# Transformer layer: windowed, stick-breaking and memory attention, then SwiGLU feed-forward

A Trainium2 kernel in Tile, and a series of changes to it. Each change is traced through the code, then its result is given.

The kernel computes one layer for 512 tokens of width 2048, splitting each fp32 operand into a high and a low part so that `mm3` forms a product from three TensorE matmuls. A pipelined plan interleaves `Stick` and `Window` attention steps with projection work; after it come the output projection, cross-attention to a memory, a SwiGLU feed-forward and three layer norms. SBUF pools share slots by tag (`x0`, `x1`, `m`, `t0`, `t2`, `t3`, `g`), and PSUM has the tags `z` and `lin` with two slots each and `tr` and `av` with one each. The scheduler derives waits from tile accesses, while `manual_schedule` keeps TensorE and the SP DMA queue in written order. Weights are staged through pool `pw` by `stage`, which `next_unit` calls ahead of use, and `Side` spreads normalisation and transposes between matmul groups.

## The kernel

This version passes the check below.

~~~python
from contextlib import ExitStack
import numpy as np
import concourse.bass as bass
import concourse.tile as tile
from concourse import mybir
from concourse._compat import with_exitstack
F32 = mybir.dt.float32
F32R = mybir.dt.float32r
AF = mybir.ActivationFunctionType
ALU = mybir.AluOpType
AX = mybir.AxisListType
P = 128
S = 512
D = 2048
NCH = D // P
NT = S // P
M = 256
FF = 5632
NFT = FF // P
ALPHA = 2.0 ** 0.25
LN_EPS = 1e-5
RMS_EPS = 1e-6
MEM_SCALE = 512.0 ** -0.5
FF_CHUNKS = [6, 6, 5, 3, 2]
LAG = 2
SIDE = 2
SIDE2 = 2
SIDE3 = 2
AHEAD = 2
HALVED = 2
def a_head(j, half):
    return 4 * (2 * (j // 4) + half) + j % 4
@with_exitstack
def layer(ctx, tc, io, out):
    nc = tc.nc
    ctx.enter_context(nc.allow_non_contiguous_dma(reason="layout"))
    ctx.enter_context(tc.manual_schedule(engines={mybir.EngineType.PE, mybir.EngineType.SP}))
    PS = bass.MemoryType.PSUM
    const = ctx.enter_context(tc.tile_pool(name="const", bufs=1))
    px = ctx.enter_context(tc.tile_pool(name="px", bufs=4))
    pm = ctx.enter_context(tc.tile_pool(name="pm", bufs=14))
    pt = ctx.enter_context(tc.tile_pool(name="pt", bufs=2))
    pg = ctx.enter_context(tc.tile_pool(name="pg", bufs=4))
    pw = ctx.enter_context(tc.tile_pool(name="pw", bufs=3))
    sm = ctx.enter_context(tc.tile_pool(name="sm", bufs=2))
    ps = ctx.enter_context(tc.tile_pool(name="ps", bufs=1, space=PS))
    dram = ctx.enter_context(tc.tile_pool(name="dram", bufs=1, space=bass.MemoryType.DRAM))
    def xtile(half, shape, name, dt=F32R):
        return px.tile(shape, dt, tag=f"x{half}", name=name)
    def mtile(shape, name, dt=F32R):
        return pm.tile(shape, dt, tag="m", name=name)
    def ttile(role, shape, name, dt=F32):
        return pt.tile(shape, dt, tag=f"t{role}", name=name)
    def gtile(shape, name, dt=F32):
        return pg.tile(shape, dt, tag="g", name=name)
    def otile(name):
        return sm.tile([P, 512], F32, tag="o", name=name, bufs=4)
    def f32(ap):
        return ap.bitcast(F32)
    def ps_z(name):
        return ps.tile([P, 2, 512], F32, tag="z", name=name, bufs=2)
    def ps_lin(name):
        return ps.tile([P, 512], F32, tag="lin", name=name, bufs=2)
    def ps_tr(name):
        return ps.tile([P, 512], F32, tag="tr", name=name)
    def ps_av(name):
        return ps.tile([P, 512], F32, tag="av", name=name)
    def four_banks(i, name):
        if i % 2 == 0:
            a, b = ps_z(f"{name}a"), ps_z(f"{name}b")
            return [a[:, 0], b[:, 0], a[:, 1], b[:, 1]]
        return [ps_lin(f"{name}a"), ps_lin(f"{name}b"), ps_tr(f"{name}c"), ps_av(f"{name}d")]
    def split(hi, lo, src):
        nc.scalar.copy(hi, src)
        return nc.vector.tensor_tensor(lo, src, f32(hi), op=ALU.subtract)
    def urgent(f, *args, **kw):
        with tc.high_priority():
            f(*args, **kw)
    def stage(src, name, parts=1):
        st = pw.tile([P, 1024], F32, tag="ws", name=f"{name}s")
        for i in range(parts):
            sl = cs(i, 1024 // parts)
            nc.sync.dma_start(st[:, sl], src[:, sl])
        return st
    def unit(src, name, parts=1):
        st = stage(src, name, parts)
        hi = pw.tile([P, 1024], F32R, tag="wh", name=f"{name}h")
        lo = pw.tile([P, 1024], F32R, tag="wl", name=f"{name}l")
        for i in range(parts):
            sl = cs(i, 1024 // parts)
            latest[0] = split(hi[:, sl], lo[:, sl], st[:, sl]).ins
        return hi, lo
    latest = [None]
    def mm3(acc, lhs, rhs, first, last):
        lh, ll = lhs
        rh, rl = rhs
        nc.tensor.matmul(acc, lh, rh, start=first, stop=False)
        nc.tensor.matmul(acc, lh, rl, start=False, stop=False)
        nc.tensor.matmul(acc, ll, rh, start=False, stop=last)
    def both(operands):
        heads = [operands(h, cs(h, 64)) for h in range(2)]
        for i, j in ((0, 0), (0, 1), (1, 0)):
            for acc, lhs, rhs in heads:
                nc.tensor.matmul(acc, lhs[i], rhs[j], start=(i, j) == (0, 0), stop=i == 1)
    def at(pair, *idx):
        return pair[0][idx], pair[1][idx]
    ALL = slice(None)
    def cs(i, w):
        return slice(i * w, (i + 1) * w)
    nc.scalar.preload_act_table_set("natural_log_exp_and_others")
    ident = const.tile([P, P], F32, name="ident")
    dmt = const.tile([P, 2, 256], F32, name="dmt")
    bd = const.tile([P, P], F32R, name="bd")
    nsink = const.tile([P, 16], F32, name="nsink")
    gq = const.tile([P, 16], F32, name="gq")
    ones = const.tile([P, 1], F32, name="ones")
    nc.gpsimd.memset(ones, 1.0)
    def load_consts():
        bdf = otile("bdf")[:, :P]
        snk = otile("snk")[:, :16]
        nc.sync.dma_start(ident, io["ident"])
        nc.sync.dma_start(dmt, io["dmt"])
        nc.sync.dma_start(bdf, io["bd"])
        nc.vector.tensor_copy(bd, bdf)
        nc.sync.dma_start(snk, io["sinks"].partition_broadcast(P))
        nc.vector.tensor_scalar_mul(nsink, snk, -1.0)
        nc.sync.dma_start(gq, io["g_mix"])
    xh = [xtile(i // 2, [P, 4, 512], f"xh{i}") for i in range(4)]
    xl = [xtile(i // 2, [P, 4, 512], f"xl{i}") for i in range(4)]
    def xc(c):
        return xh[c // 4][:, c % 4], xl[c // 4][:, c % 4]
    vb = [(mtile([P, 1024], f"vbh{t}"), mtile([P, 1024], f"vbl{t}")) for t in range(NT)]
    va = (mtile([P, NT, 256], "vah"), mtile([P, NT, 256], "val"))
    for nb in range(2):
        acc = four_banks(nb, f"v{nb}")
        for u in range(8):
            parts = 2 if nb == 0 and u == 0 else 1
            if nb == 0:
                st = stage(io["xT"][u], f"x{u}", parts).rearrange("p (c n) -> p c n", c=2)
                for c in range(2):
                    h, l = xc(2 * u + c)
                    split(h, l, st[:, c])
            w = unit(io["w_vb"][nb, u], f"wvb{nb}_{u}", parts)
            for c in range(2):
                for t in range(NT):
                    mm3(acc[t], at(xc(2 * u + c), ALL, cs(t, P)), at(w, ALL, cs(c, 512)),
                        u == 0 and c == 0, u == 7 and c == 1)
        for t in range(NT):
            split(vb[t][0][:, cs(nb, 512)], vb[t][1][:, cs(nb, 512)], acc[t])
    load_consts()
    acc = four_banks(0, "va")
    for u in range(4):
        w = unit(io["w_va"][u], f"wva{u}")
        for c in range(4):
            for t in range(NT):
                mm3(acc[t][:, :256], at(xc(4 * u + c), ALL, cs(t, P)), at(w, ALL, cs(c, 256)),
                    u == 0 and c == 0, u == 3 and c == 3)
    for t in range(NT):
        split(va[0][:, t], va[1][:, t], acc[t][:, :256])
    proj = {}
    def project(key, src, scale):
        name = key[0] + str(key[1])
        acc = ps_lin(f"pj{name}")
        for u in range(2):
            w = unit(src[u], f"w{name}_{u}")
            for c in range(8):
                mm3(acc, at(w, ALL, cs(c, P)), xc(8 * u + c), u == 0 and c == 0, u == 1 and c == 7)
                if c < 7 or u < 1:
                    yield
        hl = gtile([P, 2, 512], name, F32R)
        if scale == 1.0:
            urgent(split, hl[:, 0], hl[:, 1], acc)
        else:
            urgent(nc.scalar.activation, hl[:, 0], acc, AF.Copy, scale=scale)
            urgent(nc.vector.scalar_tensor_tensor, hl[:, 1], acc, scale, f32(hl[:, 0]), op0=ALU.mult, op1=ALU.subtract)
        proj[key] = (hl[:, 0], hl[:, 1])
        yield
    mem = {}
    def load_mem():
        mh = [xtile(0, [P, 8, M], f"mh{i}") for i in range(2)]
        ml = [xtile(0, [P, 8, M], f"ml{i}") for i in range(2)]
        for u in range(4):
            st = stage(io["memT"][u], f"mem{u}").rearrange("p (c n) -> p c n", c=4)
            sl = slice((u % 2) * 4, (u % 2) * 4 + 4)
            split(mh[u // 2][:, sl], ml[u // 2][:, sl], st)
        mem["c"] = lambda c: (mh[c // 8][:, c % 8], ml[c // 8][:, c % 8])
    def mem_project(src, name, dst):
        mc = mem["c"]
        for o in range(16):
            acc = ps_lin(f"{name}p{o}")
            for u in range(2):
                w = unit(src[o, u], f"w{name}{o}_{u}")
                for c in range(8):
                    mm3(acc[:, :M], at(w, ALL, cs(c, P)), mc(8 * u + c), u == 0 and c == 0, u == 1 and c == 7)
                    if c % 2 == 1 and (c < 7 or u < 1):
                        yield
            urgent(split, *dst(o), acc[:, :M])
            yield
    def mem_values():
        load_mem()
        th = [xtile(1, [P, 8, M], f"mvh{i}") for i in range(2)]
        tl = [xtile(1, [P, 8, M], f"mvl{i}") for i in range(2)]
        mem["v"] = lambda c: (th[c // 8][:, c % 8], tl[c // 8][:, c % 8])
        yield from mem_project(io["w_mv"], "mv", mem["v"])
    mix_d = dram.tile([8, P, 1024], F32, name="mix_d")
    class Head:
        def __init__(self, i):
            self.i = i
            self.o = None
        def take(self, av, st):
            if self.o is None:
                self.o = otile(f"o{self.i}")
            oo = self.o[:, cs(st, 256)].rearrange("p (b n) -> p b n", b=2)
            a3 = av.rearrange("p (b n) -> p b n", b=2)
            nc.scalar.copy(oo[0:64], a3[0:64, :, 0:128])
            nc.vector.tensor_copy(oo[64:128], a3[64:128, :, 128:256])
            if st == 1:
                o, i = self.o, self.i
                self.v, self.r = otile(f"v{i}"), otile(f"r{i}")
                self.sq = mtile([P, 2, 512], f"sq{i}")
                nc.scalar.activation(self.sq[:, 0], o, AF.Square)
                nc.vector.tensor_tensor(self.v, o, o, op=ALU.mult)
                nc.vector.tensor_tensor(self.sq[:, 1], self.v, f32(self.sq[:, 0]), op=ALU.subtract)
        def norm(self):
            o, i, v, r, sq = self.o, self.i, self.v, self.r, self.sq
            ms = ps_tr(f"ms{i}")
            nc.tensor.matmul(ms, bd, sq[:, 0], start=True, stop=False)
            nc.tensor.matmul(ms, bd, sq[:, 1], start=False, stop=True)
            urgent(nc.vector.tensor_scalar_add, v, ms, RMS_EPS)
            nc.scalar.activation(r, v, AF.Ln)
            nc.scalar.activation(r, r, AF.Exp, scale=-0.5)
            nc.vector.tensor_tensor(v, v, r, op=ALU.mult)
            nc.vector.tensor_tensor(v, v, r, op=ALU.mult)
            nc.vector.tensor_scalar(v, v, -0.5, 1.5, op0=ALU.mult, op1=ALU.add)
            nc.vector.tensor_tensor(r, r, v, op=ALU.mult)
            nc.vector.scalar_tensor_tensor(o, o, gq[:, i:i + 1], r, op0=ALU.mult, op1=ALU.mult)
            nc.gpsimd.dma_start(mix_d[i // 2][:, cs(i % 2, 512)], o)
    class Stick:
        def __init__(self, p, n, head, avs):
            self.p, self.n, self.head, self.avs = p, n, head, avs
            self.needs = [("kb", p), ("qb", p)]
        def scores(self):
            p, n = self.p, self.n
            q, k = proj["qb", p], proj["kb", p]
            nk = (n + 1) * P
            z = ps_z(f"zb{p}_{n}")
            both(lambda h, r: (z[:, h, :nk], at(q, r, cs(n, P)), at(k, r, slice(0, nk))))
            zz = z[:, :, :nk]
            dg = cs(n, P)
            nlt = ttile(0, [P, 2, 512], f"nl{p}_{n}")
            nl = nlt[:, :, :nk]
            a = mtile([P, 2, 512], f"a{p}_{n}", F32)
            nc.scalar.activation(nl, zz, AF.Abs)
            nc.scalar.activation(nl, nl, AF.Exp, scale=-1.0)
            nc.scalar.activation(nl, nl, AF.Ln, bias=1.0)
            nc.vector.scalar_tensor_tensor(nl, zz, 0.0, nl, op0=ALU.max, op1=ALU.add)
            nc.gpsimd.affine_select(out=nlt[:, :, dg], in_=nlt[:, :, dg], compare_op=ALU.is_gt, fill=0.0,
                                    base=0, channel_multiplier=1, pattern=[[0, 2], [-1, P]])
            for h in range(2):
                nc.vector.tensor_tensor_scan(a[:, h, :nk][:, ::-1], ones.to_broadcast([P, nk]),
                                             nlt[:, h, :nk][:, ::-1], 0.0, op0=ALU.mult, op1=ALU.add)
            nc.vector.tensor_tensor(a[:, :, :nk], zz, a[:, :, :nk], op=ALU.subtract)
            nc.scalar.activation(a[:, :, :nk], a[:, :, :nk], AF.Exp)
            nc.gpsimd.affine_select(out=a[:, :, dg], in_=a[:, :, dg], compare_op=ALU.is_gt, fill=0.0,
                                    base=0, channel_multiplier=1, pattern=[[0, 2], [-1, P]])
            self.a = a
        def parts(self):
            p, n = self.p, self.n
            def turn(kk):
                if kk == 0:
                    self.pth = ttile(2, [P, 1024], f"pbh{p}_{n}", F32R)
                    self.ptl = ttile(3, [P, 1024], f"pbl{p}_{n}", F32R)
                nn = min(2, n + 1 - kk)
                tr = ps_tr(f"trb{p}_{n}_{kk}")
                for i in range(nn):
                    for h in range(2):
                        nc.tensor.transpose(tr[:, cs(2 * i + h, P)], self.a[:, h, cs(kk + i, P)], ident)
                sl = slice(kk * 256, (kk + nn) * 256)
                urgent(split, self.pth[:, sl], self.ptl[:, sl], tr[:, :nn * 256])
            def values(kk):
                if kk == 0 and n % 2 == 0:
                    self.avs[n // 2] = ps_av(f"avb{p}_{n}")
                av = self.avs[n // 2]
                for kt in range(kk, min(kk + 2, n + 1)):
                    sl = slice(kt * 256, kt * 256 + 256)
                    mm3(av[:, cs(n % 2, 256)], at(vb[kt], ALL, cs(p, P)), (self.pth[:, sl], self.ptl[:, sl]),
                        kt == 0, kt == n)
                if n % 2 == 1 and kk + 2 >= n:
                    urgent(self.head.take, av, n // 2)
            kks = range(0, n + 1, 2)
            return [lambda kk=kk: turn(kk) for kk in kks] + [lambda kk=kk: values(kk) for kk in kks]
    class Window:
        def __init__(self, j, st, head):
            self.j, self.st, self.head = j, st, head
            self.needs = [("ka", j // 4), ("qa", j)]
        def scores(self):
            j, st = self.j, self.st
            q, k = proj["qa", j], proj["ka", j // 4]
            z = ps_z(f"za{j}_{st}")
            for b in range(2):
                n = 2 * st + b
                keys = slice(max(n - 1, 0) * P, max(n - 1, 0) * P + 256)
                both(lambda h, r: (z[:, h, cs(b, 256)], at(q, r, cs(n, P)), at(k, r, keys)))
            s = mtile([P, 2, 512], f"sa{j}_{st}", F32)
            s4 = s.rearrange("p h (b n) -> p (h b) n", b=2)
            for h in range(2):
                dist = dmt if st == 0 else dmt[:, 1:2].to_broadcast([P, 2, 256])
                slope = 2.0 ** (-8.0 * (a_head(j, h) + 1) / 16)
                nc.vector.scalar_tensor_tensor(
                    s[:, h].rearrange("p (b n) -> p b n", b=2), dist, -float(np.float32(slope)),
                    z[:, h].rearrange("p (b n) -> p b n", b=2), op0=ALU.mult, op1=ALU.add)
            mx = sm.tile([P, 4], F32, tag="mx", name=f"mx{j}_{st}")
            nm = sm.tile([P, 4], F32, tag="nm", name=f"nm{j}_{st}")
            rs = sm.tile([P, 4], F32, tag="rs", name=f"rs{j}_{st}")
            mx2 = mx.rearrange("p (h b) -> p h b", b=2)
            nm2 = nm.rearrange("p (h b) -> p h b", b=2)
            nc.vector.tensor_reduce(mx, s4, axis=AX.X, op=ALU.max)
            nsk = nsink[:, 2 * j:2 * j + 2].unsqueeze(2).to_broadcast([P, 2, 2])
            nc.vector.scalar_tensor_tensor(nm2, mx2, -1.0, nsk, op0=ALU.mult, op1=ALU.min)
            for i in range(4):
                nc.scalar.activation(s4[:, i], s4[:, i], AF.Exp, bias=nm[:, i:i + 1], accum_out=rs[:, i:i + 1])
            nc.vector.tensor_tensor(mx2, nm2, nsk, op=ALU.subtract)
            nc.scalar.activation(mx, mx, AF.Exp)
            nc.vector.tensor_tensor(rs, rs, mx, op=ALU.add)
            nc.vector.reciprocal(rs, rs)
            nc.vector.tensor_tensor(s4, s4, rs.unsqueeze(2).to_broadcast([P, 4, 256]), op=ALU.mult)
            self.s = s
        def parts(self):
            j, st = self.j, self.st
            def kts(b):
                n = 2 * st + b
                return [0] if n == 0 else [n - 1, n]
            def turn(b):
                s = self.s
                if b == 0:
                    self.pth = ttile(2, [P, 1024], f"pah{j}_{st}", F32R)
                    self.ptl = ttile(3, [P, 1024], f"pal{j}_{st}", F32R)
                tr = ps_tr(f"tra{j}_{st}_{b}")
                for i in range(len(kts(b))):
                    for h in range(2):
                        nc.tensor.transpose(tr[:, cs(2 * i + h, P)], s[:, h, b * 256 + i * P:b * 256 + (i + 1) * P], ident)
                w = len(kts(b)) * 256
                urgent(split, self.pth[:, b * 512:b * 512 + w], self.ptl[:, b * 512:b * 512 + w], tr[:, :w])
            def values(b):
                if b == 0:
                    self.av = ps_av(f"ava{j}_{st}")
                ks = kts(b)
                for i, kt in enumerate(ks):
                    sl = slice(b * 512 + i * 256, b * 512 + i * 256 + 256)
                    mm3(self.av[:, cs(b, 256)], at(va, ALL, kt, cs(j // 4, P)), (self.pth[:, sl], self.ptl[:, sl]),
                        i == 0, i == len(ks) - 1)
                if b == 1:
                    urgent(self.head.take, self.av, st)
            return [lambda: turn(0), lambda: turn(1), lambda: values(0), lambda: values(1)]
    class Filler:
        def __init__(self):
            self.todo = []
            self.done = 0
        def add(self, gen):
            self.todo.append(gen)
        def run(self, n):
            while n > 0 and self.todo:
                try:
                    next(self.todo[0])
                    n -= 1
                    self.done += 1
                except StopIteration:
                    self.todo.pop(0)
        def until(self, key):
            while key not in proj:
                self.run(1)
        def drain(self):
            while self.todo:
                self.run(1)
    fill = Filler()
    steps = []
    fill.add(project(("kb", 0), io["w_kb"][0], 1.0))
    fill.add(project(("qb", 0), io["w_qb"][0], 0.125))
    for p in range(8):
        if p % 4 == 0:
            fill.add(project(("ka", p // 4), io["w_ka"][p // 4], 1.0))
        fill.add(project(("qa", p), io["w_qa"][p], 0.125))
        if p < 7:
            fill.add(project(("kb", p + 1), io["w_kb"][p + 1], 1.0))
            fill.add(project(("qb", p + 1), io["w_qb"][p + 1], 0.125))
        hb, ha, avs = Head(8 + p), Head(p), [None, None]
        steps += [Stick(p, n, hb, avs) for n in range(4)] + [Window(p, st, ha) for st in range(2)]
    fill.add(mem_values())
    for key in steps[0].needs:
        fill.until(key)
    plan = []
    for i in range(len(steps) + LAG + 2):
        pieces = steps[i - LAG].parts() if 0 <= i - LAG < len(steps) else []
        if i < len(steps):
            pieces.insert(min(1, len(pieces)), steps[i].scores)
        prev = i - LAG - 1
        if prev >= 0 and prev % 6 in (3, 5):
            pieces.insert(min(4, len(pieces)), steps[prev].head.norm)
        plan.append(pieces)
    for k in range(0, len(plan), 6):
        lo = max(k - 1, 0)
        window = plan[lo:k + 5]
        count = sum(len(pieces) for pieces in window)
        quanta = 64 if k in (0, 24) else 48
        base, n = fill.done, 0
        for i, pieces in enumerate(window, lo):
            for key in (steps[i].needs if i < len(steps) else []) + (steps[i + 1].needs if i + 1 < len(steps) else []):
                fill.until(key)
            for piece in pieces:
                piece()
                n += 1
                fill.run(base + quanta * n // count - fill.done)
    fill.drain()
    kth = [mtile([P, 4, M], f"kth{i}") for i in range(4)]
    ktl = [gtile([P, 4, M], f"ktl{i}", F32R) for i in range(4)]
    def kt(c):
        return kth[c // 4][:, c % 4], ktl[c // 4][:, c % 4]
    mixh = [mtile([P, 2, 512], f"mixh{i}") for i in range(8)]
    mixl = [mtile([P, 2, 512], f"mixl{i}") if i < 2 else ttile((0, 2, 3)[i % 3], [P, 2, 512], f"mixl{i}", F32R)
            for i in range(8)]
    def load_mix(u):
        st = stage(mix_d[u], f"mix{u}").rearrange("p (c n) -> p c n", c=2)
        split(mixh[u], mixl[u], st)
    for i, _ in enumerate(mem_project(io["w_mk"], "mk", kt)):
        if i % 16 == 15:
            load_mix(i // 16)
    vt = mem["v"]
    vo_d = dram.tile([4, 4, P, 1024], F32, name="vo_d")
    chunks, at0 = [], 0
    for n in FF_CHUNKS:
        chunks.append(list(range(at0, at0 + n)))
        at0 += n
    def coming():
        for nb in range(4):
            for u in range(8):
                yield io["w_o"][nb, u], f"wo{nb}_{u}"
        for h in range(4):
            for nb in range(4):
                for u in range(2):
                    yield io["w_mo"][nb, h, u], f"wmo{nb}_{h}_{u}"
        for hp in range(2):
            for i2 in range(8):
                for h in (2 * hp, 2 * hp + 1):
                    yield io["w_mq"][h, i2], f"wmq{h}_{i2}"
        for half in range(2):
            for pair in range(2):
                for h in range(4):
                    for nb in (2 * pair, 2 * pair + 1):
                        yield vo_d[nb, h], f"wvo{half}_{nb}_{h}"
        def glu_units(prs, name):
            for pr in prs:
                for f in (2 * pr, 2 * pr + 1):
                    for gu in range(2):
                        for u in range(2):
                            yield io["w_gu"][f, gu, u], f"wgu{name}{f}_{gu}_{u}"
        def down_units(prs):
            for nb in range(4):
                for pr in prs:
                    yield io["w_dn"][pr, nb], f"wdn{pr}_{nb}"
        for half in range(2):
            yield from glu_units(chunks[0][:HALVED], f"{half}_")
        skip = HALVED
        for ch in chunks[:-2]:
            yield from glu_units(ch[skip:], "")
            yield from down_units(ch)
            skip = 0
        yield from glu_units(chunks[-2] + chunks[-1], "")
        yield from down_units(chunks[-2])
    source = coming()
    ahead = []
    def next_unit():
        while len(ahead) <= AHEAD:
            n = next(source, None)
            if n is None:
                break
            ahead.append(unit(*n))
        return ahead.pop(0)
    x0 = [xtile(0, [P, 2, 1024], f"x0_{t}", F32) for t in range(NT)]
    y = [[x0[t][:, i] for i in range(2)] for t in range(NT)]
    def ycol(t, nb):
        return y[t][nb // 2][:, cs(nb % 2, 512)]
    def residual(t, nb, acc):
        urgent(nc.vector.scalar_tensor_tensor, ycol(t, nb), ycol(t, nb), ALPHA, acc, op0=ALU.mult, op1=ALU.add)
    stats = {}
    def bn(name, t, nb):
        if (name, t) not in stats:
            stats[name, t] = sm.tile([P, 4, 6], F32, tag="bst", name=f"{name}st{t}", bufs=4)
        nc.vector.bn_stats(stats[name, t][:, nb], ycol(t, nb))
    for nb in range(4):
        acc = four_banks(nb, f"wo{nb}")
        for u in range(8):
            w = next_unit()
            for c in range(2):
                for t in range(NT):
                    k = 2 * u + c
                    lhs = (mixh[u][:, c, cs(t, P)], mixl[u][:, c, cs(t, P)])
                    mm3(acc[t], lhs, at(w, ALL, cs(c, 512)), k == 0, k == 15)
            if nb == 0:
                nc.sync.dma_start(y[u % 4][u // 4], io["x_nat"][u % 4, u // 4])
        for t in range(NT):
            residual(t, nb, acc[t])
            bn("n1", t, nb)
    def load_gb(gname, bname, tile_of=gtile):
        g = [tile_of([P, 1024], f"{gname}{i}", F32) for i in range(2)]
        b = [tile_of([P, 1024], f"{bname}{i}", F32) for i in range(2)]
        for i in range(2):
            nc.sync.dma_start(g[i], io[gname][cs(i, 1024)].partition_broadcast(P))
            nc.sync.dma_start(b[i], io[bname][cs(i, 1024)].partition_broadcast(P))
        return g, b
    def measure(name, ts, nbs):
        for t in ts:
            for nb in nbs:
                bn(name, t, nb)
            yield
    def layer_norm(t, name, gb, shared=(), to=None):
        yield from normalise(t, *moments(t, name), gb, shared, to or y[t])
        if to:
            y[t] = to
    def moments(t, name):
        mv = sm.tile([P, 4], F32, tag="mv", name=f"{name}mv{t}", bufs=4)
        nc.vector.bn_aggr(mv[:, 0:2], stats[name, t])
        mu, v, r0, r1 = (mv[:, i:i + 1] for i in range(4))
        nc.vector.tensor_scalar_add(v, v, LN_EPS)
        nc.scalar.activation(r0, v, AF.Ln)
        nc.scalar.activation(r0, r0, AF.Exp, scale=-0.5)
        nc.vector.scalar_tensor_tensor(r1, r0, v, r0, op0=ALU.mult, op1=ALU.mult)
        nc.vector.tensor_scalar(r1, r1, -0.5, 1.5, op0=ALU.mult, op1=ALU.add)
        nc.vector.tensor_tensor(r0, r0, r1, op=ALU.mult)
        return mu, r0
    def normalise(t, mu, r0, gb, shared, to):
        g, b = gb
        if shared:
            neg = sm.tile([P, 4], F32, tag="nm", name=f"neg{t}")[:, :1]
            nc.gpsimd.tensor_scalar_mul(neg, mu, -1.0)
        for nb in range(4):
            yc, yn = ycol(t, nb), to[nb // 2][:, cs(nb % 2, 512)]
            gc, bc = g[nb // 2][:, cs(nb % 2, 512)], b[nb // 2][:, cs(nb % 2, 512)]
            if nb in shared:
                nc.scalar.activation(yn, yc, AF.Identity, bias=neg)
                nc.gpsimd.tensor_tensor(yn, yn, gc, op=ALU.mult)
                nc.scalar.mul(yn, yn, r0)
                nc.gpsimd.tensor_tensor(yn, yn, bc, op=ALU.add)
                continue
            nc.vector.scalar_tensor_tensor(yn, yc, mu, gc, op0=ALU.subtract, op1=ALU.mult)
            yield
            nc.vector.scalar_tensor_tensor(yn, yn, r0, bc, op0=ALU.mult, op1=ALU.add)
            yield
    def transposed(name):
        hh, hl = {}, {}
        def put(t, nb, bank):
            if nb not in hh:
                hh[nb] = xtile(nb // 2, [P, 4, 512], f"{name}h{nb}")
                hl[nb] = xtile(nb // 2, [P, 4, 512], f"{name}l{nb}")
            tr = bank(f"{name}tr{t}_{nb}")
            for c in range(4):
                o = (nb % 2) * 512 + c * P
                nc.tensor.transpose(tr[:, cs(c, P)], y[t][nb // 2][:, o:o + P], ident)
            urgent(split, hh[nb][:, :, cs(t, P)], hl[nb][:, :, cs(t, P)], tr.rearrange("p (c n) -> p c n", c=4))
            yield
        return put, lambda c: (hh[c // 4][:, c % 4], hl[c // 4][:, c % 4])
    def ps_z1(name):
        return ps_z(name)[:, 0]
    spare = [ps_tr, ps_av, ps_lin, ps_lin]
    def free_bank(name):
        spare.append(spare.pop(0))
        return spare[-1](name)
    class Side(Filler):
        def run(self, n):
            if self.todo:
                with tc.issue_after(latest[0]):
                    super().run(n)
    side = Side()
    gb = load_gb("ln1_g", "ln1_b", mtile)
    put, hc = transposed("h1")
    for t in range(NT):
        to = [mtile([P, 1024], f"y{t}_{i}", F32) if t == 1 else ttile(t, [P, 1024], f"y{t}_{i}") for i in range(2)]
        side.add(layer_norm(t, "n1", gb, to=to))
    for nb in range(2):
        for t in range(NT):
            side.add(put(t, nb, free_bank))
    for h in range(4):
        for nb in range(4):
            acc = ps_z(f"vo{nb}_{h}")
            for u in range(2):
                w = next_unit()
                for c in range(2):
                    for i in range(2):
                        mm3(acc[:, i], at(vt(4 * h + 2 * u + c), ALL, cs(i, P)), at(w, ALL, cs(c, 512)),
                            u == 0 and c == 0, u == 1 and c == 1)
                side.run(SIDE)
            vs = mtile([P, 2, 512], f"vos{nb}_{h}", F32)
            urgent(nc.scalar.copy, vs, acc)
            nc.gpsimd.dma_start(vo_d[nb, h], vs)
    side.drain()
    for nb in range(2, 4):
        for t in range(NT):
            side.add(put(t, nb, free_bank))
    pth, ptl = {}, {}
    def keys(hp, i2):
        name = f"kq{hp}_{i2}"
        banks = (ps_lin, ps_lin), (ps_tr, ps_av)
        acc = [bank(f"{name}_{i}") for i, bank in enumerate(banks[i2 % 2])]
        spare[:] = banks[1 - i2 % 2]
        kh, kl = mtile([P, 2, 512], f"{name}h"), mtile([P, 2, 512], f"{name}l")
        for hh in range(2):
            w = next_unit()
            for i in range(2):
                for c in range(4):
                    o = c * 256 + i * P
                    mm3(acc[i][:, cs(hh, M)], at(w, ALL, slice(o, o + P)), kt(4 * (2 * hp + hh) + c), c == 0, c == 3)
            if hp == 0 and hh == 0:
                side.run(1)
        for i in range(2):
            urgent(split, kh[:, i], kl[:, i], acc[i])
        return kh, kl
    def soft(hp, t, sc):
        sc = sc.rearrange("p (h m) -> p h m", h=2)
        pr = otile(f"pr{hp}_{t}").rearrange("p (h m) -> p h m", h=2)
        nm = sm.tile([P, 2], F32, tag="nm", name=f"mnm{hp}_{t}")
        rs = sm.tile([P, 2], F32, tag="rs", name=f"mrs{hp}_{t}")
        nc.vector.tensor_reduce(nm, sc, axis=AX.X, op=ALU.max)
        nc.vector.tensor_scalar_mul(nm, nm, -MEM_SCALE)
        for i in range(2):
            nc.scalar.activation(pr[:, i], sc[:, i], AF.Exp, bias=nm[:, i:i + 1], scale=MEM_SCALE,
                                 accum_out=rs[:, i:i + 1])
        nc.vector.reciprocal(rs, rs)
        nc.vector.tensor_tensor(pr, pr, rs.unsqueeze(2).to_broadcast([P, 2, M]), op=ALU.mult)
        def turn(tr):
            for i in range(2):
                for m in range(2):
                    nc.tensor.transpose(tr[:, cs(2 * i + m, P)], pr[:, i, cs(m, P)], ident)
            for i in range(2):
                h = 2 * hp + i
                if h not in pth:
                    pth[h], ptl[h] = mtile([P, 2, 512], f"pmh{h}"), mtile([P, 2, 512], f"pml{h}")
                urgent(split, pth[h][:, :, cs(t, P)], ptl[h][:, :, cs(t, P)],
                       tr[:, cs(i, 256)].rearrange("p (m n) -> p m n", m=2))
        return turn
    turns = []
    def scores(acc, i2, kq, ts):
        for t in ts:
            for c in range(2):
                k = 2 * i2 + c
                mm3(acc[t], at(hc(k), ALL, cs(t, P)), at(kq, ALL, c), k == 0, k == 15)
    kq = keys(0, 0)
    for hp in range(2):
        acc = four_banks(0, f"s{hp}")
        for i2 in range(8):
            following = keys(*divmod(8 * hp + i2 + 1, 8)) if (hp, i2) != (1, 7) else None
            if i2 < 7:
                scores(acc, i2, kq, range(NT))
            kq = following if i2 < 7 else kq
            if hp == 1 and i2 in (2, 3, 4, 5):
                turns.pop(0)(ps_lin(f"ptr0_{i2}"))
        last, kq = kq, following
        done = {}
        for ts in ((0, 2), (1, 3)):
            scores(acc, 7, last, ts[:1])
            scores(acc, 7, last, ts[1:])
            done.update((t, soft(hp, t, acc[t])) for t in ts)
        turns += [done[t] for t in range(NT)]
    def pmem(h, c, t):
        return pth[h][:, c, cs(t, P)], ptl[h][:, c, cs(t, P)]
    gb2 = load_gb("ln2_g", "ln2_b")
    put, hc = transposed("h2")
    for half in range(2):
        for pair in range(2):
            acc = four_banks(1 - pair, f"pvo{half}_{pair}")
            spare[:] = [ps_tr, ps_av, ps_lin, ps_lin] if pair == 1 else [ps_z1]
            for h in range(4):
                for j in range(2):
                    nb = 2 * pair + j
                    w = next_unit()
                    if turns and half == 0 and pair == 0 and h >= 2:
                        turns.pop(0)(ps_z1(f"ptr1_{h}_{j}"))
                        if h == 2 and j == 0:
                            turns.pop(0)(ps_z1("ptr1_1"))
                    for c in range(2):
                        for i in range(2):
                            mm3(acc[2 * i + j], pmem(h, c, 2 * half + i), at(w, ALL, cs(c, 512)),
                                h == 0 and c == 0, h == 3 and c == 1)
                    side.run(SIDE2)
            for i in range(2):
                for j in range(2):
                    t, nb = 2 * half + i, 2 * pair + j
                    residual(t, nb, acc[2 * i + j])
            side.add(measure("n2", (2 * half, 2 * half + 1), (2 * pair, 2 * pair + 1)))
        for i in range(2):
            side.add(layer_norm(2 * half + i, "n2", gb2))
        if half == 0:
            for i in range(2):
                for nb in range(4):
                    side.add(put(i, nb, free_bank))
    spare[:] = [ps_tr, ps_av, ps_z1, ps_z1]
    for i in range(2):
        for nb in range(4):
            side.add(put(2 + i, nb, free_bank))
    def glu(fh, fl, ga, ua, name):
        sg = otile(name)[:, :ga.shape[-1]]
        nc.scalar.activation(sg, ga, AF.Silu)
        nc.vector.tensor_tensor(sg, sg, ua, op=ALU.mult)
        split(fh, fl, sg)
    def gate_up(a, cols):
        for u in range(2):
            w = next_unit()
            for c in range(8):
                mm3(a, at(w, ALL, cs(c, P)), at(hc(8 * u + c), ALL, cols), u == 0 and c == 0, u == 1 and c == 7)
            side.run(SIDE3)
    def ftiles(pr):
        return mtile([P, 2, 512], f"fh{pr}"), mtile([P, 2, 512], f"fl{pr}")
    def swiglu(pr):
        fh, fl = ftiles(pr)
        for i in range(2):
            acc = []
            for gu in range(2):
                acc.append(ps_lin(f"gu{2 * pr + i}_{gu}"))
                gate_up(acc[gu], ALL)
            glu(fh[:, i], fl[:, i], acc[0], acc[1], f"sg{pr}_{i}")
        return fh, fl
    def swiglu_halves(prs):
        fs = [ftiles(pr) for pr in prs]
        for half in range(2):
            cols = cs(half, 256)
            for pr, (fh, fl) in zip(prs, fs):
                for i in range(2):
                    f = 2 * pr + i
                    acc = []
                    for gu in range(2):
                        acc.append(ps_lin(f"gh{f}_{gu}_{half}")[:, :256])
                        gate_up(acc[gu], cols)
                    glu(fh[:, i, cols], fl[:, i, cols], acc[0], acc[1], f"sg{pr}_{i}_{half}")
            side.drain()
        return fs
    started = [False]
    def down(prs, fs, blocks):
        for nb in blocks:
            acc = four_banks(nb, f"dn{prs[0]}_{nb}")
            for i, pr in enumerate(prs):
                w = next_unit()
                for c in range(2):
                    for t in range(NT):
                        mm3(acc[t], at(fs[i], ALL, c, cs(t, P)), at(w, ALL, cs(c, 512)),
                            i == 0 and c == 0, i == len(prs) - 1 and c == 1)
                side.run(1)
            for t in range(NT):
                if started[0]:
                    urgent(nc.vector.tensor_tensor, ycol(t, nb), ycol(t, nb), acc[t], op=ALU.add)
                else:
                    residual(t, nb, acc[t])
        started[0] = True
    fs = swiglu_halves(chunks[0][:HALVED])
    gb = load_gb("ln3_g", "ln3_b")
    for ch in chunks[:-2]:
        fs += [swiglu(pr) for pr in ch[len(fs):]]
        down(ch, fs, range(4))
        fs = []
    f1 = [swiglu(pr) for pr in chunks[-2]]
    f2 = [swiglu(pr) for pr in chunks[-1]]
    tc.keep_in_program_order(nc.scalar.preload_act_table_set("natural_log_exp_and_others"))
    res = {}
    def resident():
        for pr in chunks[-1]:
            for half in range(2):
                wh, wl = xtile(half, [P, 2, 1024], f"rh{pr}_{half}"), xtile(half, [P, 2, 1024], f"rl{pr}_{half}")
                for i in range(2):
                    nb = 2 * half + i
                    split(wh[:, i], wl[:, i], stage(io["w_dn"][pr, nb], f"wdn{pr}_{nb}"))
                    res[pr, nb] = (wh[:, i], wl[:, i])
                    yield
    down(chunks[-2], f1, [0])
    side.add(resident())
    down(chunks[-2], f1, [1, 2, 3])
    side.drain()
    for t in range(NT):
        acc = four_banks(t, f"dl{t}")
        n = len(chunks[-1])
        for nb in range(4):
            for i, pr in enumerate(chunks[-1]):
                for c in range(2):
                    mm3(acc[nb], at(f2[i], ALL, c, cs(t, P)), at(res[pr, nb], ALL, cs(c, 512)),
                        i == 0 and c == 0, i == n - 1 and c == 1)
            urgent(nc.vector.tensor_tensor, ycol(t, nb), ycol(t, nb), acc[nb], op=ALU.add)
            urgent(bn, "n3", t, nb)
        for _ in layer_norm(t, "n3", gb, {2: (2, 3), 3: (3,)}.get(t, ())):
            pass
        for nb in range(4):
            nc.sync.dma_start(out[cs(t, P), cs(nb, 512)], ycol(t, nb))
def _tiles_ws(w):
    k, n = w.shape
    return np.ascontiguousarray(w.reshape(k // 1024, 8, P, n // P, P).transpose(3, 0, 2, 1, 4)).reshape(
        n // P, k // 1024, P, 1024)
def _tiles_as(w):
    k, n = w.shape
    return np.ascontiguousarray(w.reshape(k // 256, 2, P, n // 512, 512).transpose(3, 0, 2, 1, 4)).reshape(
        n // 512, k // 256, P, 1024)
def _arrange(inp):
    a = {k: np.asarray(v) for k, v in inp.items()}
    x, mem = a["x"][0], a["mem"][0]
    w_in = a["w_in"][0]
    order = [a_head(j, half) for j in range(8) for half in range(2)]
    rows = np.concatenate([np.arange(h * 64, h * 64 + 64) for h in order])
    r = {}
    r["xT"] = np.ascontiguousarray(x.T.reshape(8, 2, P, S).transpose(0, 2, 1, 3)).reshape(8, P, 1024)
    r["x_nat"] = np.ascontiguousarray(x.reshape(NT, P, 2, 1024).transpose(0, 2, 1, 3))
    r["memT"] = np.ascontiguousarray(mem.T.reshape(4, 4, P, M).transpose(0, 2, 1, 3)).reshape(4, P, 1024)
    r["w_qa"] = _tiles_ws(w_in[:, :1024][:, rows])
    r["w_ka"] = _tiles_ws(w_in[:, 1024:1280])
    r["w_va"] = np.ascontiguousarray(w_in[:, 1280:1536].reshape(4, 4, P, 256).transpose(0, 2, 1, 3)).reshape(4, P, 1024)
    r["w_qb"] = _tiles_ws(w_in[:, 1536:2560])
    r["w_kb"] = _tiles_ws(w_in[:, 2560:3584])
    r["w_vb"] = _tiles_as(w_in[:, 3584:4608])
    w_o = a["w_o"][0]
    r["w_o"] = _tiles_as(np.concatenate([w_o[:1024][rows], w_o[1024:]], axis=0))
    r["g_mix"] = np.ascontiguousarray(
        np.concatenate([a["g_swa"][0][rows], a["g_sb"][0]]).reshape(16, P).T)
    r["sinks"] = np.ascontiguousarray(a["sinks"][0][order])
    w_kv = a["w_kv_mem"][0]
    r["w_mk"] = _tiles_ws(w_kv[:, :D])
    r["w_mv"] = _tiles_ws(w_kv[:, D:])
    wq = a["w_q_mem"][0].T
    r["w_mq"] = np.ascontiguousarray(wq.reshape(4, 4, P, 8, 256).transpose(0, 3, 2, 1, 4)).reshape(4, 8, P, 1024)
    r["w_mo"] = np.ascontiguousarray(_tiles_as(a["w_o_mem"][0])).reshape(4, 4, 2, P, 1024)
    w_gu = a["w_gate_up"][0]
    r["w_gu"] = np.ascontiguousarray(np.stack([_tiles_ws(w_gu[:, :FF]), _tiles_ws(w_gu[:, FF:])], axis=1))
    r["w_dn"] = np.ascontiguousarray(_tiles_as(a["w_down"][0]).transpose(1, 0, 2, 3))
    for n in ("ln1_g", "ln1_b", "ln2_g", "ln2_b", "ln3_g", "ln3_b"):
        r[n] = np.ascontiguousarray(a[n][0])
    r["ident"] = np.eye(P, dtype=np.float32)
    bd = np.zeros((P, P), np.float32)
    bd[:64, :64] = bd[64:, 64:] = 1.0 / 64
    r["bd"] = bd
    q = np.arange(P)[:, None]
    kk = np.arange(256)[None]
    far = np.float32(1e30)
    d0, d1 = q - kk, q + P - kk
    dm0 = np.where(d0 >= 0, d0, far).astype(np.float32)
    dm1 = np.where((d1 >= 0) & (d1 < P), d1, far).astype(np.float32)
    r["dmt"] = np.ascontiguousarray(np.stack([dm0, dm1], axis=1))
    return r
def kernel(**inputs):
    import concourse.bacc as bacc
    from concourse.bass_utils import run_bass_kernel_spmd
    arrays = _arrange(inputs)
    nc = bacc.Bacc("TRN2", target_bir_lowering=False, num_devices=1)
    io = {k: nc.dram_tensor(f"in_{k}", v.shape, mybir.dt.from_np(v.dtype), kind="ExternalInput").ap()
          for k, v in arrays.items()}
    out = nc.dram_tensor("out_0", (S, D), F32, kind="ExternalOutput").ap()
    with tile.TileContext(nc) as tc:
        layer(tc, io, out)
    r = run_bass_kernel_spmd(nc, [{f"in_{k}": v for k, v in arrays.items()}], core_ids=[0])
    return r.results[0]["out_0"].reshape(1, S, D)
~~~

## The check

Each version is built for the chip and then run in the instruction-level simulator with its race detector on. The run must end, and the outputs must be finite and agree with the reference within bounds. A version can fail by a data race (a PSUM bank conflict among them), a semaphore race, a deadlock, NaN or inf, wrong values, a read of memory that it has not written, or a refusal by the build. The simulator fills memory that was never written with NaN and refuses most reads of bytes that still belong to an earlier tile. Tile gives a tile its slot at its first write; tiles of one tag take their slots in the order in which the code first writes them, while other ready work may be reordered; a deadlock over slots is found when the kernel is built.

## Change 1, to the kernel above

~~~diff
--- before.py
+++ after.py
@@ -97,11 +97,6 @@
         nc.tensor.matmul(acc, lh, rh, start=first, stop=False)
         nc.tensor.matmul(acc, lh, rl, start=False, stop=False)
         nc.tensor.matmul(acc, ll, rh, start=False, stop=last)
-    def both(operands):
-        heads = [operands(h, cs(h, 64)) for h in range(2)]
-        for i, j in ((0, 0), (0, 1), (1, 0)):
-            for acc, lhs, rhs in heads:
-                nc.tensor.matmul(acc, lhs[i], rhs[j], start=(i, j) == (0, 0), stop=i == 1)
     def at(pair, *idx):
         return pair[0][idx], pair[1][idx]
     ALL = slice(None)
@@ -226,7 +221,7 @@
             ms = ps_tr(f"ms{i}")
             nc.tensor.matmul(ms, bd, sq[:, 0], start=True, stop=False)
             nc.tensor.matmul(ms, bd, sq[:, 1], start=False, stop=True)
-            urgent(nc.vector.tensor_scalar_add, v, ms, RMS_EPS)
+            nc.vector.tensor_scalar_add(v, ms, RMS_EPS)
             nc.scalar.activation(r, v, AF.Ln)
             nc.scalar.activation(r, r, AF.Exp, scale=-0.5)
             nc.vector.tensor_tensor(v, v, r, op=ALU.mult)
@@ -244,7 +239,9 @@
             q, k = proj["qb", p], proj["kb", p]
             nk = (n + 1) * P
             z = ps_z(f"zb{p}_{n}")
-            both(lambda h, r: (z[:, h, :nk], at(q, r, cs(n, P)), at(k, r, slice(0, nk))))
+            for h in range(2):
+                r = cs(h, 64)
+                mm3(z[:, h, :nk], at(q, r, cs(n, P)), at(k, r, slice(0, nk)), True, True)
             zz = z[:, :, :nk]
             dg = cs(n, P)
             nlt = ttile(0, [P, 2, 512], f"nl{p}_{n}")
@@ -297,10 +294,12 @@
             j, st = self.j, self.st
             q, k = proj["qa", j], proj["ka", j // 4]
             z = ps_z(f"za{j}_{st}")
-            for b in range(2):
-                n = 2 * st + b
-                keys = slice(max(n - 1, 0) * P, max(n - 1, 0) * P + 256)
-                both(lambda h, r: (z[:, h, cs(b, 256)], at(q, r, cs(n, P)), at(k, r, keys)))
+            for h in range(2):
+                r = cs(h, 64)
+                for b in range(2):
+                    n = 2 * st + b
+                    k0 = max(n - 1, 0) * P
+                    mm3(z[:, h, cs(b, 256)], at(q, r, cs(n, P)), at(k, r, slice(k0, k0 + 256)), True, True)
             s = mtile([P, 2, 512], f"sa{j}_{st}", F32)
             s4 = s.rearrange("p h (b n) -> p (h b) n", b=2)
             for h in range(2):
@@ -411,19 +410,36 @@
                 n += 1
                 fill.run(base + quanta * n // count - fill.done)
     fill.drain()
-    kth = [mtile([P, 4, M], f"kth{i}") for i in range(4)]
-    ktl = [gtile([P, 4, M], f"ktl{i}", F32R) for i in range(4)]
+    kts = [mtile([P, 4, M], f"kt{i}") if i % 4 == 1 else ttile({0: 0, 2: 2, 3: 3}[i % 4], [P, 4, M], f"kt{i}", F32R)
+           for i in range(8)]
     def kt(c):
-        return kth[c // 4][:, c % 4], ktl[c // 4][:, c % 4]
+        return kts[c // 4][:, c % 4], kts[4 + c // 4][:, c % 4]
     mixh = [mtile([P, 2, 512], f"mixh{i}") for i in range(8)]
-    mixl = [mtile([P, 2, 512], f"mixl{i}") if i < 2 else ttile((0, 2, 3)[i % 3], [P, 2, 512], f"mixl{i}", F32R)
-            for i in range(8)]
+    mixl = [gtile([P, 2, 512], f"mixl{i}", F32R) if i < 4 else xtile(0, [P, 2, 512], f"mixl{i}") for i in range(8)]
     def load_mix(u):
         st = stage(mix_d[u], f"mix{u}").rearrange("p (c n) -> p c n", c=2)
         split(mixh[u], mixl[u], st)
     for i, _ in enumerate(mem_project(io["w_mk"], "mk", kt)):
-        if i % 16 == 15:
-            load_mix(i // 16)
+        if i % 16 == 15 and i // 16 < 8 and i // 16 % 2:
+            load_mix(i // 32)
+    kp_d = dram.tile([2, 8, P, 1024], F32, name="kp_d")
+    for hp in range(2):
+        for i2 in range(8):
+            kq = mtile([P, 2, 512], f"kq{hp}_{i2}", F32)
+            acc = [ps_lin(f"kq{hp}_{i2}_0"), ps_lin(f"kq{hp}_{i2}_1")] if i2 % 2 else [
+                ps_tr(f"kq{hp}_{i2}_0"), ps_av(f"kq{hp}_{i2}_1")]
+            for hh in range(2):
+                h = 2 * hp + hh
+                w = unit(io["w_mq"][h, i2], f"wmq{h}_{i2}")
+                for i in range(2):
+                    for c in range(4):
+                        o = c * 256 + i * P
+                        mm3(acc[i][:, cs(hh, M)], at(w, ALL, slice(o, o + P)), kt(4 * h + c), c == 0, c == 3)
+            for i in range(2):
+                urgent(nc.scalar.copy, kq[:, i], acc[i])
+            nc.gpsimd.dma_start(kp_d[hp, i2], kq)
+            if hp == 1 and i2 % 2 == 0:
+                load_mix(4 + i2 // 2)
     vt = mem["v"]
     vo_d = dram.tile([4, 4, P, 1024], F32, name="vo_d")
     chunks, at0 = [], 0
~~~

The change issues the score matmuls head by head, drops the raised priority of one add in `norm`, rehouses `kts` and `mixl`, reorders `load_mix`, and adds key products stored to `kp_d`. Two things are to be checked: whether the `x0` slots holding `mixl[4]` to `mixl[7]` come free before the `wo` blocks need the `x0_{t}` tiles, and whether the `t0`, `t2` and `t3` slots holding `kts` come free before `layer_norm` writes there.

`mixl[4]` to `mixl[7]` now come from `xtile(0, ...)`, and pool `px` has `bufs=4`, so these four tiles fill tag `x0`. Every `wo` block reads them at `u` = 4 to 7 through `mixl[u][:, c, cs(t, P)]`, so none is released before block `nb` = 3. The first write of `x0_0` is the load into `y[u % 4][u // 4]` at `nb == 0`, `u` = 0, and it needs one of those slots.

Block 3 opens `four_banks(3, ...)`: two `lin` tiles, one `tr`, one `av`. Block 1 holds all of these until `residual(t, 1, acc[t])` has read them, and that call also reads `ycol(t, 1)`, a part of `x0_{t}`. The load waits for block 3, block 3 for the residuals of block 1, and those for the load. The circle is closed with zero free `x0` slots.

`kt0` and `kt4` fill both slots of `t0`, and `keys` reads them behind the `put` transposes that need `y0_{i}` in that tag. This second circle comes later, because `moments` needs all four `wo` blocks.

Verdict: it deadlocks.

Result: the version deadlocked.

~~~text
DeadlockException: Deadlock detected!
Tile x0_0_8221 (needed by I-8269, InstDMACopy from kernel.py::515) is waiting for a slot of tag 'x0' of pool 'px' (bufs=4); all of that tag's slots are held by mixl4_6119, mixl5_6120, mixl6_6121, mixl7_6122.
If the tiles on a line above must be live at the same time, raise bufs= for their tag or give some of them another tag.
  line 864, in kernel: with tile.TileContext(nc) as tc:
~~~

## Change 2, to the kernel above

~~~diff
--- before.py
+++ after.py
@@ -529,21 +529,13 @@
         return mu, r0
     def normalise(t, mu, r0, gb, shared, to):
         g, b = gb
-        if shared:
-            neg = sm.tile([P, 4], F32, tag="nm", name=f"neg{t}")[:, :1]
-            nc.gpsimd.tensor_scalar_mul(neg, mu, -1.0)
         for nb in range(4):
             yc, yn = ycol(t, nb), to[nb // 2][:, cs(nb % 2, 512)]
+            engine = nc.gpsimd if nb in shared else nc.vector
             gc, bc = g[nb // 2][:, cs(nb % 2, 512)], b[nb // 2][:, cs(nb % 2, 512)]
-            if nb in shared:
-                nc.scalar.activation(yn, yc, AF.Identity, bias=neg)
-                nc.gpsimd.tensor_tensor(yn, yn, gc, op=ALU.mult)
-                nc.scalar.mul(yn, yn, r0)
-                nc.gpsimd.tensor_tensor(yn, yn, bc, op=ALU.add)
-                continue
-            nc.vector.scalar_tensor_tensor(yn, yc, mu, gc, op0=ALU.subtract, op1=ALU.mult)
+            engine.scalar_tensor_tensor(yn, yc, mu, gc, op0=ALU.subtract, op1=ALU.mult)
             yield
-            nc.vector.scalar_tensor_tensor(yn, yn, r0, bc, op0=ALU.mult, op1=ALU.add)
+            engine.scalar_tensor_tensor(yn, yn, r0, bc, op0=ALU.mult, op1=ALU.add)
             yield
     def transposed(name):
         hh, hl = {}, {}
~~~

The change computes the `shared` column blocks of `normalise` with two `scalar_tensor_tensor` calls on `nc.gpsimd`, replacing four operations split between ScalarE and GpSimd. Two things are to be checked: whether `yn` in those blocks still gets the same normalised value before the output DMA reads it, and whether the build accepts `scalar_tensor_tensor` on `nc.gpsimd` with the per-partition scalars `mu` and `r0`.

The last loop passes `(2, 3)` as `shared` for `t` = 2 and `(3,)` for `t` = 3, and `to` stays `y[t]`. The two calls form `(yc - mu) * gc` and then `yn * r0 + bc`, the same expression as the four operations they replace, and no remaining line reads `neg`. The generator is exhausted before `nc.sync.dma_start(out[cs(t, P), cs(nb, 512)], ycol(t, nb))`, whose source is the tile just written, so the DMA depends on the second call. The values and their order hold.

`engine = nc.gpsimd if nb in shared else nc.vector` sends three column blocks to GpSimd. The operands are legal in themselves: `yc` and `gc` lie in SBUF, and `mu` and `r0` are one-column slices of `mv`. The instruction is not. `scalar_tensor_tensor` runs only on the Vector engine, and every other call of it in the kernel is written `nc.vector.scalar_tensor_tensor`.

The norms `n1` and `n2`, and `n3` for `t` = 0 and 1, leave `shared` empty and stay on `nc.vector`. The first call on the wrong engine is the one with `mu` at `t` = 2, `nb` = 2, and the build refuses it.

Verdict: the build refuses it.

Result: the version was refused by the build.

~~~text
ValueError: I-20400: Engine Pool is invalid for TensorScalarPtr instruction. Must be DVE. A scalar_tensor_tensor runs only on the Vector engine (DVE), and the compiler refuses the program. Use nc.vector.scalar_tensor_tensor
  line 841, in kernel: layer(tc, io, out)
  line 776, in layer: for _ in layer_norm(t, "n3", gb, {2: (2, 3), 3: (3,)}.get(t, ())):
  line 516, in layer_norm: yield from normalise(t, *moments(t, name), gb, shared, to or y[t])
  line 536, in normalise: engine.scalar_tensor_tensor(yn, yc, mu, gc, op0=ALU.subtract, op1=ALU.mult)
~~~

## Change 3, to the kernel above

~~~diff
--- before.py
+++ after.py
@@ -411,19 +411,36 @@
                 n += 1
                 fill.run(base + quanta * n // count - fill.done)
     fill.drain()
-    kth = [mtile([P, 4, M], f"kth{i}") for i in range(4)]
-    ktl = [gtile([P, 4, M], f"ktl{i}", F32R) for i in range(4)]
+    kts = [mtile([P, 4, M], f"kt{i}") if i % 4 == 1 else ttile({0: 0, 2: 2, 3: 3}[i % 4], [P, 4, M], f"kt{i}", F32R)
+           for i in range(8)]
     def kt(c):
-        return kth[c // 4][:, c % 4], ktl[c // 4][:, c % 4]
+        return kts[c // 4][:, c % 4], kts[4 + c // 4][:, c % 4]
     mixh = [mtile([P, 2, 512], f"mixh{i}") for i in range(8)]
-    mixl = [mtile([P, 2, 512], f"mixl{i}") if i < 2 else ttile((0, 2, 3)[i % 3], [P, 2, 512], f"mixl{i}", F32R)
-            for i in range(8)]
+    mixl = [gtile([P, 2, 512], f"mixl{i}", F32R) if i < 4 else xtile(0, [P, 2, 512], f"mixl{i}") for i in range(8)]
     def load_mix(u):
         st = stage(mix_d[u], f"mix{u}").rearrange("p (c n) -> p c n", c=2)
         split(mixh[u], mixl[u], st)
     for i, _ in enumerate(mem_project(io["w_mk"], "mk", kt)):
-        if i % 16 == 15:
-            load_mix(i // 16)
+        if i % 16 == 15 and i // 16 < 8 and i // 16 % 2:
+            load_mix(i // 32)
+    kp_d = dram.tile([2, 8, P, 1024], F32, name="kp_d")
+    for hp in range(2):
+        for i2 in range(8):
+            kq = mtile([P, 2, 512], f"kq{hp}_{i2}", F32)
+            acc = [ps_lin(f"kq{hp}_{i2}_0"), ps_lin(f"kq{hp}_{i2}_1")] if i2 % 2 else [
+                ps_tr(f"kq{hp}_{i2}_0"), ps_av(f"kq{hp}_{i2}_1")]
+            for hh in range(2):
+                h = 2 * hp + hh
+                w = unit(io["w_mq"][h, i2], f"wmq{h}_{i2}")
+                for i in range(2):
+                    for c in range(4):
+                        o = c * 256 + i * P
+                        mm3(acc[i][:, cs(hh, M)], at(w, ALL, slice(o, o + P)), kt(4 * h + c), c == 0, c == 3)
+            for i in range(2):
+                urgent(nc.scalar.copy, kq[:, i], acc[i])
+            nc.gpsimd.dma_start(kp_d[hp, i2], kq)
+            if hp == 1 and i2 % 2 == 0:
+                load_mix(4 + i2 // 2)
     vt = mem["v"]
     vo_d = dram.tile([4, 4, P, 1024], F32, name="vo_d")
     chunks, at0 = [], 0
~~~

The change moves `kts` mostly into `ttile` slots and `mixl` into `gtile` and `xtile(0)` slots, respaces `load_mix`, and adds a loop storing key products to `kp_d`. Two things are to be checked: whether the last reads of `kts` by `keys` can precede the writes of `y{t}_{i}` into the same tags, and whether the last reads of `mixl[4]` to `mixl[7]` can precede the loads of `x0_{t}`.

Pool `pt` has `bufs=2` for each tag: `kt0` and `kt4` fill `t0`, `kt2` and `kt6` fill `t2`, `kt3` and `kt7` fill `t3`. `keys` still reads them, and it is written after the `vo` loop and its `side.drain()`. Within that loop `put` transposes `y[0]`, whose tiles `y0_0` and `y0_1` need tag `t0`. `manual_schedule` keeps TensorE in written order, so the transposes wait for a slot that only the `keys` matmuls behind them can free. That is one circle, but `normalise` first needs statistics from all four `wo` blocks.

`mixl[4]` to `mixl[7]` hold all four `x0` slots, and blocks `nb` = 0 to 3 each read them at `u` = 4 to 7. The load of `x0_0` stands at `nb == 0`, `u` = 0. Block 2 takes both `z` slots through `four_banks(2, ...)`; block 0 holds them until `residual(t, 0, acc[t])`, which reads `ycol(t, 0)` in `x0_{t}`.

So the load waits for block 2's reads of `mixl[4]`, block 2 for block 0's residuals, and those for the load. This circle is met first, inside the `wo` blocks.

Verdict: it deadlocks.

Result: the version deadlocked.

~~~text
DeadlockException: Deadlock detected!
Tile x0_0_8221 (needed by I-8269, InstDMACopy from kernel.py::516) is waiting for a slot of tag 'x0' of pool 'px' (bufs=4); all of that tag's slots are held by mixl4_6119, mixl5_6120, mixl6_6121, mixl7_6122.
If the tiles on a line above must be live at the same time, raise bufs= for their tag or give some of them another tag.
  line 865, in kernel: with tile.TileContext(nc) as tc:
~~~

## Change 4, to the kernel above

~~~diff
--- before.py
+++ after.py
@@ -672,9 +672,9 @@
                     nb = 2 * pair + j
                     w = next_unit()
                     if turns and half == 0 and pair == 0 and h >= 2:
-                        turns.pop(0)(ps_z1(f"ptr1_{h}_{j}"))
+                        turns.pop(0)(ps_lin(f"ptr1_{h}_{j}"))
                         if h == 2 and j == 0:
-                            turns.pop(0)(ps_z1("ptr1_1"))
+                            turns.pop(0)(ps_lin("ptr1_1"))
                     for c in range(2):
                         for i in range(2):
                             mm3(acc[2 * i + j], pmem(h, c, 2 * half + i), at(w, ALL, cs(c, 512)),
@@ -684,7 +684,7 @@
                 for j in range(2):
                     t, nb = 2 * half + i, 2 * pair + j
                     residual(t, nb, acc[2 * i + j])
-            side.add(measure("n2", (2 * half, 2 * half + 1), (2 * pair, 2 * pair + 1)))
+                    bn("n2", t, nb)
         for i in range(2):
             side.add(layer_norm(2 * half + i, "n2", gb2))
         if half == 0:
@@ -780,8 +780,8 @@
                     mm3(acc[nb], at(f2[i], ALL, c, cs(t, P)), at(res[pr, nb], ALL, cs(c, 512)),
                         i == 0 and c == 0, i == n - 1 and c == 1)
             urgent(nc.vector.tensor_tensor, ycol(t, nb), ycol(t, nb), acc[nb], op=ALU.add)
-            urgent(bn, "n3", t, nb)
-        for _ in layer_norm(t, "n3", gb, {2: (2, 3), 3: (3,)}.get(t, ())):
+            bn("n3", t, nb)
+        for _ in layer_norm(t, "n3", gb):
             pass
         for nb in range(4):
             nc.sync.dma_start(out[cs(t, P), cs(nb, 512)], ycol(t, nb))
~~~

The change gives the late `turns` banks from `ps_lin` instead of `ps_z1`, runs `bn` for `n2` directly after each `residual`, and drops the priority of `bn` and the shared columns in the last normalisation. Two things are to be checked: whether a `lin` slot can come free for `ptr1_2_0` while `acc` of `pvo0_0` is open, and whether all four blocks of `stats["n2", t]` are written before `moments` reads them.

`four_banks(1 - pair, ...)` with `pair` = 0 takes the odd branch, so `acc[0]` and `acc[1]` are `ps_lin` tiles. Tag `lin` has `bufs=2`, and the matmuls at `h` = 0 open both: `j` = 0 writes `acc[0]`, `j` = 1 writes `acc[1]`. They stay held through the last matmul, at `h == 3 and c == 1`, and the `residual` that reads them.

At `h` = 2, `j` = 0 the first remaining turn asks for `ptr1_2_0`, a third `lin` tile, with zero slots free. The next matmuls into `acc[0]` read `pmem(2, c, 0)`, columns of `pth[2]` and `ptl[2]` that only this turn writes, by `split` from its bank. The turn waits for `residual`, `residual` for the matmuls at `h` = 2, and those for the turn. The circle is closed by data alone.

`bn("n2", t, nb)` follows each `residual`. Pair 0 covers blocks 0 and 1, pair 1 covers 2 and 3, and `layer_norm` is added after both, so `moments` reads four written blocks. That place holds, as do the `n3` values, but the `lin` circle stops the build.

Verdict: it deadlocks.

Result: the version deadlocked.

~~~text
DeadlockException: Deadlock detected!
Tile ptr1_2_0_10714 (needed by I-10715, InstMatmult from kernel.py::631) is waiting for a slot of tag 'lin' of pool 'ps' (bufs=2); all of that tag's slots are held by pvo0_0a_10632, pvo0_0b_10633.
Tile wvo0_1_3h_10750 (needed by I-10752, InstTensorCopy from kernel.py::74) is waiting for a slot of tag 'wh' of pool 'pw' (bufs=3); all of that tag's slots are held by wvo0_0_2h_10674, wvo0_0_3h_10710, wvo0_1_2h_10692.
Tile wvo0_2_1s_10832 (needed by I-10833, InstDMACopy from kernel.py::83) is waiting for a slot of tag 'ws' of pool 'pw' (bufs=3); all of that tag's slots are held by wvo0_1_3s_10748, wvo0_2_0s_10775, wvo0_3_0s_10802.
If the tiles on a line above must be live at the same time, raise bufs= for their tag or give some of them another tag.
  line 848, in kernel: with tile.TileContext(nc) as tc:
~~~

## Change 5, to the kernel above

~~~diff
--- before.py
+++ after.py
@@ -28,6 +28,7 @@
 SIDE3 = 2
 AHEAD = 2
 HALVED = 2
+TURN = 2
 def a_head(j, half):
     return 4 * (2 * (j // 4) + half) + j % 4
 @with_exitstack
@@ -671,10 +672,8 @@
                 for j in range(2):
                     nb = 2 * pair + j
                     w = next_unit()
-                    if turns and half == 0 and pair == 0 and h >= 2:
+                    if turns and 2 * h + j >= TURN:
                         turns.pop(0)(ps_z1(f"ptr1_{h}_{j}"))
-                        if h == 2 and j == 0:
-                            turns.pop(0)(ps_z1("ptr1_1"))
                     for c in range(2):
                         for i in range(2):
                             mm3(acc[2 * i + j], pmem(h, c, 2 * half + i), at(w, ALL, cs(c, 512)),
~~~

The change issues the remaining `turns` one per unit once `2 * h + j` reaches `TURN`, instead of starting them at `h == 2` with two at once. Two things are to be checked: whether the columns of `pth` and `ptl` that each `pmem` call reads are written by a turn issued earlier, and whether the `z` slots taken by `ps_z1` can be released by `soft` without waiting on later TensorE work.

After the `hp` loop `turns` holds four entries, `t` = 0 to 3 for heads 2 and 3; those for heads 0 and 1 were popped at `i2` = 2 to 5. In half 0, pair 0, `2 * h + j` reaches 2, 3, 4 and 5 at units (1,0), (1,1), (2,0) and (2,1), one pop each. Columns `t` = 0 and 1 of `pth[2]` and `pth[3]` are issued before unit (2,0), the first to read head 2, and half 0 reads only those two. Columns 2 and 3 follow at units (2,0) and (2,1), and only half 1 reads them. Every `pmem` has an earlier writer, and the list is empty before pair 1 opens its `z` banks.

In pair 0 `acc` occupies `lin`, `lin`, `tr` and `av`, so no open accumulation holds a `z` slot. The two `z` tiles of `s1` are read in `soft` by `tensor_reduce` and the `Exp` activations, fed by score matmuls issued earlier. `pr` is an SBUF tile, so the turns do not keep those banks. Each turn's own bank is freed by its two `split` calls. No later TensorE work is in the chain.

Verdict: it passes the check.

Result: the version passed the check.

## Change 6, to the kernel above

~~~diff
--- before.py
+++ after.py
@@ -395,7 +395,7 @@
             pieces.insert(min(1, len(pieces)), steps[i].scores)
         prev = i - LAG - 1
         if prev >= 0 and prev % 6 in (3, 5):
-            pieces.insert(min(4, len(pieces)), steps[prev].head.norm)
+            pieces.insert(min(4 if prev % 6 == 3 else 2, len(pieces)), steps[prev].head.norm)
         plan.append(pieces)
     for k in range(0, len(plan), 6):
         lo = max(k - 1, 0)
~~~

The change inserts `head.norm` for a finished `Window` head at position two of its `plan` row instead of at its end. Two things are to be checked: whether `sq`, `v` and `r` of that head are created by `take` before `norm` is called, and whether the single `tr` slot that `ms` needs can be released without waiting on the `values` piece that now follows.

A step with `prev % 6 == 5` is a `Window` with `st` = 1, and its `norm` goes into row `prev + 3`. That row holds the parts of the next `Stick` with `n` = 0: `turn(0)`, the inserted `scores`, and `values(0)`. Position 2 is before `values(0)`; for the last head the row is empty and the index is 0. The window's `values(1)` lies one row earlier and calls `take` with `st == 1`, which sets `v`, `r` and `sq`. Rows run in order, so `norm` finds them and its matmuls wait for the writes of `sq`.

Tag `tr` has one slot. `turn(0)` takes it first, and its `split` on ScalarE and VectorE frees it. The split fills tags `t2` and `t3`, two slots each, where the holder being replaced had its `values` issued two rows earlier. `ms` comes next: two matmuls read `bd` and `sq`, and `urgent(nc.vector.tensor_scalar_add, v, ms, RMS_EPS)` empties it.

`values(0)` with `n` = 0 uses an `av` tile, calls no `take` and writes nothing that `norm` reads. So TensorE passes `norm` and then reaches it, with the first-write order in every tag unchanged.

Verdict: it passes the check.

Result: the version passed the check.

## Change 7, to the kernel above

~~~diff
--- before.py
+++ after.py
@@ -297,10 +297,12 @@
             j, st = self.j, self.st
             q, k = proj["qa", j], proj["ka", j // 4]
             z = ps_z(f"za{j}_{st}")
-            for b in range(2):
-                n = 2 * st + b
-                keys = slice(max(n - 1, 0) * P, max(n - 1, 0) * P + 256)
-                both(lambda h, r: (z[:, h, cs(b, 256)], at(q, r, cs(n, P)), at(k, r, keys)))
+            for h in range(2):
+                r = cs(h, 64)
+                for b in range(2):
+                    n = 2 * st + b
+                    k0 = max(n - 1, 0) * P
+                    mm3(z[:, h, cs(b, 256)], at(q, r, cs(n, P)), at(k, r, slice(k0, k0 + 256)), True, True)
             s = mtile([P, 2, 512], f"sa{j}_{st}", F32)
             s4 = s.rearrange("p h (b n) -> p (h b) n", b=2)
             for h in range(2):
@@ -411,19 +413,36 @@
                 n += 1
                 fill.run(base + quanta * n // count - fill.done)
     fill.drain()
-    kth = [mtile([P, 4, M], f"kth{i}") for i in range(4)]
-    ktl = [gtile([P, 4, M], f"ktl{i}", F32R) for i in range(4)]
+    kts = [mtile([P, 4, M], f"kt{i}") if i % 4 == 1 else ttile({0: 0, 2: 2, 3: 3}[i % 4], [P, 4, M], f"kt{i}", F32R)
+           for i in range(8)]
     def kt(c):
-        return kth[c // 4][:, c % 4], ktl[c // 4][:, c % 4]
+        return kts[c // 4][:, c % 4], kts[4 + c // 4][:, c % 4]
     mixh = [mtile([P, 2, 512], f"mixh{i}") for i in range(8)]
-    mixl = [mtile([P, 2, 512], f"mixl{i}") if i < 2 else ttile((0, 2, 3)[i % 3], [P, 2, 512], f"mixl{i}", F32R)
-            for i in range(8)]
+    mixl = [gtile([P, 2, 512], f"mixl{i}", F32R) if i < 4 else xtile(0, [P, 2, 512], f"mixl{i}") for i in range(8)]
     def load_mix(u):
         st = stage(mix_d[u], f"mix{u}").rearrange("p (c n) -> p c n", c=2)
         split(mixh[u], mixl[u], st)
     for i, _ in enumerate(mem_project(io["w_mk"], "mk", kt)):
-        if i % 16 == 15:
-            load_mix(i // 16)
+        if i % 16 == 15 and i // 16 < 8 and i // 16 % 2:
+            load_mix(i // 32)
+    kp_d = dram.tile([2, 8, P, 1024], F32, name="kp_d")
+    for hp in range(2):
+        for i2 in range(8):
+            kq = mtile([P, 2, 512], f"kq{hp}_{i2}", F32)
+            acc = [ps_lin(f"kq{hp}_{i2}_0"), ps_lin(f"kq{hp}_{i2}_1")] if i2 % 2 else [
+                ps_tr(f"kq{hp}_{i2}_0"), ps_av(f"kq{hp}_{i2}_1")]
+            for hh in range(2):
+                h = 2 * hp + hh
+                w = unit(io["w_mq"][h, i2], f"wmq{h}_{i2}")
+                for i in range(2):
+                    for c in range(4):
+                        o = c * 256 + i * P
+                        mm3(acc[i][:, cs(hh, M)], at(w, ALL, slice(o, o + P)), kt(4 * h + c), c == 0, c == 3)
+            for i in range(2):
+                urgent(nc.scalar.copy, kq[:, i], acc[i])
+            nc.gpsimd.dma_start(kp_d[hp, i2], kq)
+            if hp == 1 and i2 % 2 == 0:
+                load_mix(4 + i2 // 2)
     vt = mem["v"]
     vo_d = dram.tile([4, 4, P, 1024], F32, name="vo_d")
     chunks, at0 = [], 0
~~~

The change issues the `Window` score matmuls head by head through `mm3`, rehouses `kts` and `mixl`, respaces `load_mix`, and adds a loop storing key products to `kp_d`. Two things are to be checked: whether `x0_{t}` can get its `x0` slots while `mixl[4]` to `mixl[7]` are read in every `wo` block, and whether `y{t}_{i}` can get its `ttile` slots while `keys` still has to read `kts`.

Tag `x0` has four slots, and `mixl[4]` to `mixl[7]`, made by `xtile(0, ...)`, hold all of them when the `wo` blocks start. Block `nb` = 0 first reads `mixl[4]` at `u` = 4, and blocks 1 to 3 read it again. The load of `x0_0` is written on `nc.sync` at `nb == 0`, `u` = 0, when `next_unit` with `AHEAD = 2` has staged units 0, 1 and 2. Unit 3 is staged at `u` = 1, behind the load, because `manual_schedule` keeps SP in written order.

The Trainium skill, "DMA: Bandwidth & Descriptors", says that a semaphore wait sits on the issuing sequencer, so the waiting load holds up every later SP transfer. TensorE stops at `u` = 3 without its weights and never reaches `u` = 4. The load needs a slot of `mixl`, `mixl[4]` needs its reads, and those need weights queued behind the load: a deadlock.

`kt0` and `kt4` fill `t0`, and `keys` reads them behind the `put` transposes of `y0_{i}`. That second circle is reached only after all four `wo` blocks. The `Window` matmuls still finish each accumulation before the next starts in its bank.

Verdict: it deadlocks.

Result: the version deadlocked.

~~~text
DeadlockException: Deadlock detected!
Tile x0_0_8221 (needed by I-8269, InstDMACopy from kernel.py::518) is waiting for a slot of tag 'x0' of pool 'px' (bufs=4); all of that tag's slots are held by mixl4_6119, mixl5_6120, mixl6_6121, mixl7_6122.
If the tiles on a line above must be live at the same time, raise bufs= for their tag or give some of them another tag.
  line 867, in kernel: with tile.TileContext(nc) as tc:
~~~
